# A change to a kernel

A Trainium2 kernel in raw Bass. Each change is traced through the code before it is run; then its result is given, and at the end why.

## The inputs

From the reference program:

~~~python
D_MODEL = 1024
BATCH = 1
SEQ = 512
DEPTH = 2
HEAD_DIM = 64
ATTN_HEADS = 8
ATTN_KV_HEADS = 2
ATTN_GROUP = ATTN_HEADS // ATTN_KV_HEADS
WINDOW = 128
ATTN_BLOCK = 128
ROPE_THETA = 10000.0
RET_HEADS = 4
RET_DK = 64
RET_DV = 64
RET_CHUNK = 128
GLA_HEADS = 4
GLA_DK = 32
GLA_DV = 64
GLA_CHUNK = 64
GLA_GATE_RANK = 16
GLA_GATE_NORMALIZER = 16.0
EPS = 1e-6
ATTN_W = ATTN_HEADS * HEAD_DIM
RET_W = RET_HEADS * RET_DV
GLA_W = GLA_HEADS * GLA_DV
D_MIX = ATTN_W + RET_W + GLA_W
IN_SIZES = (
    ATTN_HEADS * HEAD_DIM, ATTN_KV_HEADS * HEAD_DIM, ATTN_KV_HEADS * HEAD_DIM, ATTN_W,
    RET_HEADS * RET_DK, RET_HEADS * RET_DK, RET_HEADS * RET_DV, RET_W,
    GLA_HEADS * GLA_DK, GLA_HEADS * GLA_DK, GLA_HEADS * GLA_DV, GLA_W,
    GLA_GATE_RANK,
)
D_IN = sum(IN_SIZES)
IN_SPLITS = [int(s) for s in np.cumsum(IN_SIZES)[:-1]]
GRID_W = 64
CTX_LEN = 256
Q_BLOCK = 128
NEG_INF = -1e30
A_Q_HEADS = 8
A_KV_HEADS = 2
A_GROUP = A_Q_HEADS // A_KV_HEADS
B_HEADS = 8
def setup_inputs(seed=0):
    out = dict(first_inputs(seed))
    for name, value in second_inputs(seed + 1).items():
        if name != "x":
            out[name + "_2"] = value
    return out
def setup_inputs(seed=0):
    import zlib
    import numpy as np
    out = dict(_drawn_inputs(seed))
    spreads = {}
    factors = {'b_mod': 2.86,
     'pre_norm_gain': 3.553,
     'post_norm_gain': 6.371,
     'attn_sinks': 8.0,
     'gla_gate_b': 8.0,
     'gla_norm_gain': 8.0,
     'ev_sink_2': 8.0,
     'ev_q_norm_2': 6.237,
     'od_qk_norm_2': 8.0,
     'od_lambda_2': 8.0,
     'od_subln_2': 2.746}
    for name, (base, spread) in spreads.items():
        noise = np.random.default_rng([zlib.crc32(name.encode()), seed]).standard_normal(out[name].shape)
        drawn = base * np.exp(spread * noise) if base else spread * noise
        out[name] = __import__('jax').numpy.asarray(drawn.astype(out[name].dtype))
    for name, factor in factors.items():
        out[name] = (out[name] * factor).astype(out[name].dtype)
    return out
~~~

## The kernel

This version passes the check below. Parts that the changes do not touch are left out, as marked.

~~~python
from contextlib import ExitStack
import math
import numpy as np
import concourse.bass as bass
from concourse import mybir
F32 = mybir.dt.float32
F32R = mybir.dt.float32r
BF16 = mybir.dt.bfloat16
I32 = mybir.dt.int32
U32 = mybir.dt.uint32
ALU = mybir.AluOpType
ACT = mybir.ActivationFunctionType
AX = mybir.AxisListType.X
P = 128
D = 1024
KT = D // P
S = 512
CTX = 256
XT = S // P
CT = CTX // P
TOK = S + CTX
DEPTH = 2
EPS = 1e-6
NEG = -1e30
HALF = 512
# ... lines 26 to 36 left out
    at, cols = 0, {}
# ... lines 38 to 41 left out
STATIC_COLS, STATIC_W = _layout([("ident", P), ("ones", P)])
# ... lines 43 to 57 left out
    src, dst = np.arange(P)[:, None], np.arange(P)[None, :]
# ... lines 59 to 65 left out
    part = np.arange(P)[:, None] // 64
# ... lines 67 to 84 left out
        half = width // 4
# ... lines 86 to 91 left out
        for name, parts in (("cos", cos), ("sin", sin)):
# ... lines 93 to 96 left out
    def __init__(self, sem):
        self.sem, self.planned = sem, 0
    def plan(self, n):
        before = self.planned
        self.planned += n
        return before
class Steps:
    def __init__(self, eng, sem):
        self.eng, self.sem, self.n = eng, sem, 0
    def mark(self, ins):
        self.n += 1
        ins.then_inc(self.sem, 1)
        return self.n
    def chain(self, ins):
        self.eng.wait_ge(self.sem, self.mark(ins))
def build(nc, a, out):
    with ExitStack() as ctx:
        base = (nc.sbuf_base + 31) // 32 * 32
        room = nc.sbuf_usable_end - base
        place = [0]
        def at(name, shape, dt, offset):
            assert offset + int(np.prod(shape[1:])) * mybir.dt.size(dt) <= room, (name, offset)
            return nc.alloc_sbuf_tensor_at(name, shape, dt, offset=base + offset)
        def static(name, shape, dt=F32):
            t = at(name, shape, dt, place[0])
            place[0] += (int(np.prod(shape[1:])) * mybir.dt.size(dt) + 31) // 32 * 32
            return t
        def region(start):
            where = [start]
            def take(name, shape, dt=F32):
                t = at(name, shape, dt, where[0])
                where[0] += (int(np.prod(shape[1:])) * mybir.dt.size(dt) + 31) // 32 * 32
                return t
            take.where = where
            return take
        def signal(name):
            return Signal(ctx.enter_context(nc.semaphore(name)))
        ps = ctx.enter_context(nc.psum_tensor("ps", [P, 8, HALF], F32))
        X = static("x_tokens", [P, XT + CT, D])
        ht_at = place[0]
        HT = static("h_transposed", [P, 2, KT, TOK], F32R)
# ... lines 138 to 141 left out
        aux_at = place[0]
# ... lines 143 to 145 left out
        gate_rows = static("gate_rows", [P, 4, D])
        mod_cols = static("mod_columns", [P, 8, KT, 2])
        c_raw = static("c_raw", [P, 3, KT])
# ... lines 149 to 155 stand in the diff
        identb = static("ident_bf16", [P, P], BF16)
        window = static("window_bf16", [P, 2 * P], BF16)
        small_at, SMALL = place[0], 5696
        arena = small_at + SMALL
        ident = con[:, slice(*STATIC_COLS["ident"])]
        ones = con[:, slice(*STATIC_COLS["ones"])]
# ... lines 162 to 174 stand in the diff
        w_hi_ready, w_lo_ready, w_used = signal("w_hi_ready"), signal("w_lo_ready"), signal("w_used")
        phase_done = signal("phase_done")
        out_landed = signal("out_landed")
        dve_step, act_step, pool_step = signal("dve_step"), signal("act_step"), signal("pool_step")
        units_done = {"act": 0, "pool": 0, "pe": 0}
        phases_done = {"pe": 0, "act": 0, "dve": 0, "pool": 0}
        def phase_end(eng, name):
            phases_done[name] += 1
# ... lines 183 to 189 stand in the diff
        stream = []
        ring = {"weight": [], "mod": []}
        def ring_slot(sp, kind):
            u = len(stream)
            if u >= 4:
                before, n = stream[u - 4]
                sp.wait_ge((w_lo_ready if before == "weight" else mod_unit).sem, n + 1)
# ... lines 197 to 203 left out
        def weights_high(act, k, n):
            i = units_done["act"]
            units_done["act"] += 1
            u = ring["weight"][i]
            act.wait_ge(w_landed[u % 4].sem, 16 * (u // 4 + 1))
            if i >= 2:
                act.wait_ge(w_used.sem, i - 1)
            act.activation(w_hi[:, i % 2, 0:k * n], w_raw[:, u % 4, 0:k * n], ACT.Copy).then_inc(w_hi_ready.sem, 1)
        def weights_low(pool, k, n):
            i = units_done["pool"]
            units_done["pool"] += 1
            u = ring["weight"][i]
            pool.wait_ge(w_hi_ready.sem, i + 1)
            pool.tensor_tensor(w_lo[:, i % 2, 0:k * n], w_raw[:, u % 4, 0:k * n],
                               w_hi[:, i % 2, 0:k * n].bitcast(F32), ALU.subtract).then_inc(w_lo_ready.sem, 1)
# ... lines 219 to 228 left out
        mod_unit, mod_summed, mod_turned, mod_kept = (signal(n) for n in ("mod_unit", "mod_summed", "mod_turned", "mod_kept"))
        mod_ready = signal("mod_bias_cleared")
        turns_before = []
        class ModJob:
# ... lines 233 to 288 left out
            def turn(self, pe):
                pe.wait_ge(mod_summed.sem, self.k + 1)
                for r in range(self.turns):
                    m = self.turn0 + r
                    if m >= 2:
                        pe.wait_ge(mod_kept.sem, m - 1)
# ... lines 295 to 302 left out
            def keep(self, act):
# ... lines 304 to 315 stand in the diff
                    for n, kind, gain, targets in vectors for half in range(2)]
        class Modulation:
            def __init__(self, jobs, other_loads):
                self.jobs, self.other_loads = jobs, other_loads
# ... lines 320 to 333 left out
            def scalar(self, act):
                for job in self.jobs:
# ... lines 336 to 421 stand in the diff
                    weights_high(act, 2, HALF)
# ... lines 423 to 431 left out
        class MixTransposed:
# ... lines 433 to 463 left out
            def vector(self, dve):
                for g, (kt, tiles) in enumerate(self.groups):
# ... lines 466 to 471 left out
                    ins.then_inc(ht_low.sem, 1)
# ... lines 473 to 476 left out
        acc_ready, acc_free = signal("acc_ready"), signal("acc_free")
        class Linear:
            def __init__(self, w, chunks, dst, mods=()):
                self.w, self.chunks, self.dst = w, chunks, dst
                self.mods = list(mods) + [[]] * (len(chunks) - len(mods))
                self.a0 = acc_ready.plan(sum(len(t) - 1 for _, _, t in chunks))
                self.f0 = acc_free.plan(sum(len(t) for _, _, t in chunks))
# ... lines 484 to 494 stand in the diff
                            jobs[0].load(sp, q)
# ... lines 496 to 498 left out
            def scalar(self, act):
                before = []
                for c, ((c0, n, tiles), jobs) in enumerate(zip(self.chunks, self.mods)):
                    steps = self.beside["act"].get(c, [])
                    for q in range(4):
                        if c or q >= 2:
# ... lines 505 to 510 stand in the diff
                    before = jobs
                for job in before:
                    job.keep(act)
# ... lines 514 to 523 stand in the diff
                    for q in range(4):
# ... lines 525 to 528 left out
            def tensor(self, pe):
                first = 0
                for (c0, n, tiles), jobs in zip(self.chunks, self.mods):
                    for q in range(4):
                        w = weights_use(pe, 2, n)
# ... lines 534 to 539 stand in the diff
                                kt = 2 * q + j
                                if first == 0 and i == 0:
                                    wait_features(pe, self.source, kt)
                                ins = matmul3(pe, ps[:, i % 6, 0:n], [HT[:, s, kt, t * P:(t + 1) * P] for s in range(2)],
                                              [w[s][:, j, :] for s in range(2)], start=(kt == 0), stop=(kt == KT - 1))
                            if q == 3 and t != tiles[-1]:
                                ins.then_inc(acc_ready.sem, 1)
                        ins.then_inc(w_used.sem, 1)
# ... lines 548 to 550 left out
                    first += len(tiles)
# ... lines 552 to 597 stand in the diff
                pass
# ... lines 599 to 602 left out
        class Attention:
            TURN_BANK, SUM_BANK = 7, 6
# ... lines 605 to 649 left out
            def wait(self, eng, s, count):
                if count > 0:
                    eng.wait_ge(s.sem, self.b[s] + count)
# ... lines 653 to 814 left out
                    ins = dve.tensor_scalar(x["dst"], sums, self.st[:, 5, r:r + 1], None, ALU.mult)
                elif x["kind"] == "gated":
                    self.wait(dve, s_norm, 2 * s + 2)
                    ins = dve.tensor_tensor(x["dst"], sums, x["other"], ALU.mult)
                else:
                    ins = dve.tensor_copy(x["dst"], sums)
# ... lines 821 to 873 left out
            def square(self, act, s):
                o = self.order[s]
                self.wait(act, s_out, s + 1)
                self.wait(act, s_squared, o)
                act.activation(self.squares[3], self.steps[s]["dst"], ACT.Square, accum_out=self.squares[0][:, o:o + 1]).then_inc(s_squared.sem, 1)
# ... lines 879 to 895 left out
        def turn(srcs):
            return [("turn", s.shape[1], i * P, s) for i, s in enumerate(srcs)]
        class Pieces:
            def __init__(self, groups, pool=None):
                self.groups, self.pool = groups, pool
                self.t0 = made.plan(len(groups))
                self.kept = []
                free = 0
                for g in groups:
                    if "mask" in g or free % 2:
                        s = kept_v
                    else:
                        s = kept_a
                    free += "mask" not in g
                    self.kept.append((s, s.plan(1) + 1))
# ... lines 911 to 942 left out
                            ins = eng.tensor_scalar(dst, src, group["scale"], None, ALU.mult)
# ... lines 944 to 956 left out
            def __init__(self, act=None, dve=None, pool=None, sp=None):
                none = lambda eng: None
                self.scalar, self.vector, self.gpsimd, self.sync = act or none, dve or none, pool or none, sp or none
# ... lines 960 to 962 left out
        f_out, f_added = signal("ffn_out_ready"), signal("ffn_out_added")
# ... lines 964 to 970 stand in the diff
                self.w_in, self.w_out, self.T = w_in, w_out, tiles
# ... lines 972 to 980 left out
                for p, part in enumerate(self.parts):
# ... lines 982 to 984 left out
                    for h in range(2):
                        u += len(part)
                        self.out_unit[p, h] = self.w0 + u
# ... lines 988 to 993 stand in the diff
                for p, part in enumerate(self.parts):
# ... lines 995 to 1017 left out
            def scalar(self, act):
                n, before = self.T * P, None
                w, k = self.segs[0][1], len(self.segs)
                for p, part in enumerate(self.parts):
                    for g in part:
# ... lines 1023 to 1029 left out
                        act.wait_ge(w_used.sem, self.gate_unit[g])
# ... lines 1031 to 1035 left out
                    for i in range(2 * len(part)):
                        weights_high(act, 2, HALF)
                        if i == 1:
                            self.split_hidden(act, before, True)
                            before = None
# ... lines 1041 to 1049 stand in the diff
                    for g in part:
                        if g:
# ... lines 1052 to 1057 left out
                        before = g
                    for i in range(2 * len(part)):
                        weights_low(pool, 2, HALF)
                        if i == 1:
# ... lines 1062 to 1068 stand in the diff
                    for g in part:
                        for _ in range(3 if len(part) == 3 else 4):
                            if units:
                                job, q = units.pop(0)
                                job.sum(dve, q)
                        self.wait(dve, f_silu, g + 1)
                        dve.wait_ge(w_used.sem, self.up_unit[g])
                        self.wait(dve, f_low, 2 * g)
                        for a in range(2):
                            view = lambda z: z[:, a, 0:n].rearrange("p (s w) -> p s w", w=w)
# ... lines 1079 to 1086 stand in the diff
                            else:
                                dve.wait_ge(w_used.sem, self.out_unit[p, h])
                            if p == 0:
                                ins = dve.tensor_copy(y, ps[:, t, :])
                            else:
# ... lines 1092 to 1097 stand in the diff
                    for g in part:
                        for what, free in ((0, f_silu), (4, f_full)):
                            for half in range(2):
                                w = weights_use(pe, 4, GROUP)
                                if half == 0:
                                    self.wait(pe, free, g if free is f_silu else 2 * g)
                                    if what and p and g == part[0] and self.mods[p - 1]:
                                        job = self.mods[p - 1][-1]
                                        pe.wait_ge(mod_kept.sem, job.turn0 + job.turns)
                                for a in range(2):
                                    for s, (c0, n) in enumerate(self.segs):
                                        bank = what + a * k + s
                                        if half == 0 and p and g == part[0] and bank < self.T:
                                            self.wait(pe, f_added, i - self.T + bank + 1)
# ... lines 1112 to 1147 left out
        take = region(arena)
# ... lines 1149 to 1154 left out
        turns = at("turns", [P, XT, 2, 64], F32, take.where[0] - 2 * XT * 2 * 64 * 4 - 640 * 4)
        angle = at("angle", [P, XT, 2, 64], F32, aux_at)
        take = region(aux_at)
# ... lines 1158 to 1187 left out
        take = region(ht_at)
# ... lines 1189 to 1197 left out
        take = region(ht_at)
# ... lines 1199 to 1207 left out
        take = region(levels_at)
# ... lines 1209 to 1214 left out
        schedule = []
# ... lines 1216 to 1223 left out
            def sp(eng):
                for dst, src in early:
                    eng.dma_start(dst, src, allow_slow_non_contiguous=True).then_inc(early_landed.sem, 16)
# ... lines 1227 to 1289 left out
            def sp(eng):
                if l:
                    sp_waits_phase(eng, barrier)
                for dst, src in small_loads:
                    eng.dma_start(dst, src, allow_slow_non_contiguous=True).then_inc(load_in.sem, 16)
# ... lines 1295 to 1313 left out
                def step(eng):
                    eng.wait_ge(sines_ready.sem, 3)
                    linear.wait_copied(eng, chunk)
                    for t in range(XT):
                        x = P1[:, t, c0:c1]
                        dve_s.chain(rotate(eng, dve_s, x, x, cos1[:, t, which], sin1[:, t, which], (c1 - c0) // 64, 1, 32, rope_tmp_one))
                return step
            def silu_columns(c0, n, chunk, t):
                def step(eng):
                    linear.wait_copied(eng, chunk)
                    x = P1[:, t, c0:c0 + n]
                    eng.activation(x, x, ACT.Silu)
# ... lines 1326 to 1476 left out
            def __init__(self):
                n = len(LEVELS)
                self.b = {s: s.plan(n) for s in (g_sub, g_ref, g_fac, g_ql, g_kl)}
                self.b[g_mm], self.b[g_cp] = g_mm.plan(n + 1), g_cp.plan(n + 1)
            def wait(self, eng, s, n):
                if n > 0:
                    eng.wait_ge(s.sem, self.b[s] + n)
# ... lines 1484 to 1545 left out
        take = region(arena)
# ... lines 1547 to 1552 left out
        take = region(ht_at)
        rope_p2 = at("rope_tmp_pool_two", [P, 64], F32, EV_END)
        latent_junk = at("latent_squares", [P, 384], F32, EV_END + 4 * 64)
        take = region(ht_at)
# ... lines 1557 to 1560 left out
        take = region(ht_at)
# ... lines 1562 to 1567 left out
        take = region(arena)
        PO = take("proj_odd", [P, XT + CT, OD_IN])
        rope_tmp_odd = take("rope_tmp_odd", [P, 640])
        take = region(ht_at)
# ... lines 1572 to 1602 left out
            def sp(eng):
                sp_waits_phase(eng, barrier)
                for dst, src in small_loads:
                    eng.dma_start(dst, src, allow_slow_non_contiguous=True).then_inc(load_in.sem, 16)
# ... lines 1607 to 1748 left out
        def layer_odd():
            g = lambda i: a["norm_g_2"][1, i]
            small_loads = [
                (con2[:, :], a["two"]),
                (qk_gain[:, :, :], a["od_qk_norm_2"][0].partition_broadcast(P)),
# ... lines 1754 to 1765 stand in the diff
                                   lambda t, c0, n: PO[:, t, c0:c0 + n], [[job] for job in jobs]))
            linear = schedule[-1]
            parts = [(t, 0, 10) if t < XT else (t, 8, 10) for t in allt]
            m0, r0 = ms_ready.plan(1), rstd_ready.plan(4)
            def lambda_sums(eng):
                eng.wait_ge(load_in.sem, loaded)
# ... lines 1772 to 1774 left out
                eng.tensor_reduce(lam_sum[:, :], lam_prod[:, :, :], AX, ALU.add).then_inc(lambda_summed.sem, 1)
# ... lines 1776 to 1790 left out
                def step(eng):
                    c = slice(15 * i, 15 * i + 15)
                    eng.wait_ge(ms_ready.sem, m0 + 1)
                    eng.tensor_tensor(headr[:, c], headms[:, c], half64[:, c], ALU.pow).then_inc(rstd_ready.sem, 1)
# ... lines 1795 to 1808 left out
            def rotate_diff(c0, chunk):
                def step(eng):
                    linear.wait_copied(eng, chunk)
                    for t in xt:
# ... lines 1813 to 1818 stand in the diff
            groups = []
# ... lines 1820 to 1855 left out
        schedule.append(Work(act=lambda eng: eng.wait_ge(x_landed.sem, 16 * XT)))
# ... lines 1857 to 1920 left out
~~~

## The check

Each version is built for the chip and then run in the instruction-level simulator with its race detector on. The run must end, and the outputs must be finite and agree with the reference within bounds. A version can fail by a data race, a semaphore race, a deadlock, NaN or inf, wrong values, a read of memory that it has not written, or a refusal by the build. The simulator fills memory that was never written with NaN and refuses most reads of bytes that still belong to an earlier tile.

## Change 1, to the kernel above

~~~diff
--- before.py
+++ after.py
@@ -149,7 +149,7 @@
         c_act = static("c_act", [P, 2, KT, 2])
         mod_bias = static("mod_bias", [P, 2, HALF])
         mod_gain = static("mod_gain", [P, HALF])
-        sumsq = static("sumsq", [P, 2, 8])
+        sumsq = static("sumsq", [P, 3, 8])
         meansq = static("meansq", [P, 2, 8])
         rstd = static("rstd", [P, 32])
         minus_half = static("minus_half", [P, 32])
@@ -162,13 +162,17 @@
         mod_acc_aux = at("mod_acc_aux", [P, 2, 2, HALF], F32, aux_at + 2 * D * 2)
         mod_acc_gates = at("mod_acc_gates", [P, 2, 2, HALF], F32, gate_rows_at)
         take = region(arena)
-        xn = take("x_normed", [P, XT + CT, D])
-        junk = take("square_junk", [P, D])
-        h_full = take("h_full", [P, 2, HALF])
+        take("y_room", [P, XT + CT, D])
+        square_junk = take("square_junk", [P, D])
+        h_full = take("h_full", [P, 4, HALF])
+        row_scales = take("row_scales", [P, XT + CT, P])
+        y_junk = take("y_square_junk", [P, HALF])
+        ffn_y_junk = at("ffn_y_square_junk", [P, HALF], F32, aux_at)
+        ffn_square_junk = at("ffn_square_junk", [P, D], F32, aux_at + D * 4)
+        ffn_row_scales = at("ffn_row_scales", [P, XT + CT, P], F32, aux_at + 2 * D * 4)
         take = region(arena)
         Y = take("y_tokens", [P, XT + CT, D])
         act_t = take("ffn_hidden", [P, 2, 6, TOK], F32R)
-        res_junk = at("residual_junk", [P, D], F32, arena + (XT + CT) * D * 4)
         dve_s = act_s = pool_s = None
         load_in = signal("inputs_landed")
         w_landed = [signal(f"w_landed{i}") for i in range(4)]
@@ -183,7 +187,9 @@
             eng.drain().then_inc(phase_done.sem, 1)
             eng.wait_ge(phase_done.sem, 4 * phases_done[name])
         def flows(phase):
-            return isinstance(phase, (NormTransposed, MixTransposed)) or isinstance(phase, FirstWeights) or (isinstance(phase, Residual) and not phase.last)
+            if isinstance(phase, (Linear, FeedForward)):
+                return phase.residual is not None
+            return isinstance(phase, (NormTransposed, MixTransposed, FirstWeights)) or (isinstance(phase, Residual) and not phase.last)
         def sp_waits_phase(sp, n):
             assert not (n and flows(schedule[n - 1]))
             sp.wait_ge(phase_done.sem, 4 * sum(not flows(p) for p in schedule[:n]))
@@ -304,12 +310,14 @@
                 for r in range(self.turns):
                     m = self.turn0 + r
                     act.wait_ge(mod_turned.sem, m + 1)
+                    root = 1.0 if self.kind == "shift" else D ** 0.5
                     if self.kind == "gate":
-                        ins = act.activation(gate_rows[:, self.targets[r], self.half * HALF:(self.half + 1) * HALF], ps[:, 6 + m % 2, :], ACT.Copy)
+                        ins = act.activation(gate_rows[:, self.targets[r], self.half * HALF:(self.half + 1) * HALF], ps[:, 6 + m % 2, :],
+                                             ACT.Copy, scale=root)
                     else:
                         n = len(self.conds)
                         ins = act.activation(mod_cols[:, self.targets[0], 4 * self.half:4 * self.half + 4, 0:n].rearrange("p j r -> p r j"),
-                                             ps[:, 6 + m % 2, 0:4 * n].rearrange("p (r j) -> p r j", j=4), ACT.Copy)
+                                             ps[:, 6 + m % 2, 0:4 * n].rearrange("p (r j) -> p r j", j=4), ACT.Copy, scale=root)
                     ins.then_inc(mod_kept.sem, 1)
         def mod_jobs(w, bias, vectors, conds, acc):
             return [ModJob(w, bias, kind, gain, conds, targets, half, n * D + half * HALF, acc)
@@ -336,86 +344,127 @@
                     job.keep(act)
             def gpsimd(self, pool):
                 pass
-        sq_ready, ms_ready, rstd_ready, xn_ready = (signal(n) for n in ("squares_ready", "meansq_ready", "rstd_ready", "xn_ready"))
+        sq_ready, ms_ready, rstd_ready, scales_ready = (signal(n) for n in ("squares_ready", "meansq_ready", "rstd_ready", "row_scales_ready"))
         ht_turned, ht_high, ht_full, ht_low = (signal(n) for n in ("ht_turned", "ht_high", "ht_full", "ht_low"))
+        ht_turned_ctx = signal("ht_turned_ctx")
         def wait_features(pe, source, kt):
             pe.wait_ge(ht_low.sem, source.g0 + (kt + 1) * len(source.groups) // KT)
         def wait_bank(pe, source, bank):
             if bank in source.bank_done:
                 pe.wait_ge(source.bank_signal.sem, source.bank_done[bank])
-        x_added = signal("x_added")
-        def row_rstd(pool, which, t, squares):
-            pool.wait_ge(sq_ready.sem, squares)
-            ms = meansq[:, which, t:t + 1]
-            pool_s.chain(pool.tensor_scalar(ms, sumsq[:, which, t:t + 1], 1.0 / D, EPS, ALU.mult, ALU.add))
-            pool.tensor_tensor(rstd[:, 8 * which + t:8 * which + t + 1], ms, minus_half[:, 0:1], ALU.pow).then_inc(rstd_ready.sem, 1)
+        x_added, y_squared, y_rstd = signal("x_added"), signal("y_squared"), signal("y_rstd_ready")
         class NormTransposed:
-            def __init__(self, with_ctx, shift, scale, prime, sp=None):
-                self.prime, self.sp = prime, sp
-                self.before = schedule[-1]
-                self.added = self.before.x0 if isinstance(self.before, Residual) else None
+            def __init__(self, with_ctx, shift, scale, prime):
+                self.prime = prime
+                self.host, self.added, self.ahead = None, None, []
                 self.T = XT + (CT if with_ctx else 0)
+                self.order = list(range(self.T))
+                if isinstance(schedule[-1], Residual):
+                    before = schedule[-1]
+                    before.norm, self.host, self.added = self, before.host, before
+                    self.ahead = list(range(before.T, self.T))
+                    self.order = self.ahead + list(range(before.T))
+                ffn = isinstance(self.host, FeedForward)
+                self.junk, self.diag = (ffn_square_junk, ffn_row_scales) if ffn else (square_junk, row_scales)
+                self.place = {t: i for i, t in enumerate(self.order)}
                 self.shift, self.scale = shift, scale
                 self.q0, self.r0 = sq_ready.plan(self.T), rstd_ready.plan(self.T)
-                self.x0 = xn_ready.plan(self.T)
+                self.x0 = scales_ready.plan(self.T)
                 kinds = [(0, range(0, XT)), (1, range(XT, XT + CT))][:1 + with_ctx]
                 self.groups = [(kt, r, tiles) for kt in range(KT) for r, tiles in kinds]
-                self.t0 = ht_turned.plan(len(self.groups))
+                self.t0, self.tc0 = ht_turned.plan(KT), ht_turned_ctx.plan(KT * with_ctx)
                 self.g0 = ht_low.plan(len(self.groups))
                 self.h0 = ht_high.plan(len(self.groups))
                 self.f0 = ht_full.plan(len(self.groups))
-                self.bank_signal = ht_full
-                self.bank_done = {b: self.f0 + len(self.groups) - 8 + b + 1 for b in range(8)}
+                if with_ctx:
+                    x_banks, ctx_banks = [4, 5, 7, 0, 2, 3, 4, 5], [6, 6, 1, 1, 6, 6, 7, 7]
+                    self.spot = {(kt, 0): (x_banks[kt], 0) for kt in range(KT)}
+                    self.spot.update({(kt, 1): (ctx_banks[kt], kt % 2 * CT * P) for kt in range(KT)})
+                else:
+                    self.spot = {(kt, 0): (kt, 0) for kt in range(KT)}
+                self.bank_signal, self.bank_done = ht_full, {}
+                for g, (kt, r, tiles) in enumerate(self.groups):
+                    self.bank_done[self.spot[kt, r][0]] = self.f0 + g + 1
+            def square(self, act, t):
+                if self.added is not None and t not in self.ahead:
+                    act.wait_ge(x_added.sem, self.added.x0 + t + 1)
+                i = self.place[t]
+                if i:
+                    act.wait_ge(sq_ready.sem, self.q0 + i)
+                act.activation(self.junk[:, :], X[:, t, :], ACT.Square, accum_out=sumsq[:, 2, t:t + 1]).then_inc(sq_ready.sem, 1)
+            def factor(self, pool, t):
+                pool.wait_ge(sq_ready.sem, self.q0 + self.place[t] + 1)
+                ms = meansq[:, 1, t:t + 1]
+                pool_s.chain(pool.tensor_scalar(ms, sumsq[:, 2, t:t + 1], D * EPS, None, ALU.add))
+                pool.tensor_tensor(rstd[:, 8 + t:9 + t], ms, minus_half[:, 0:1], ALU.pow).then_inc(rstd_ready.sem, 1)
+            def diagonal(self, act, t):
+                act.wait_ge(rstd_ready.sem, self.r0 + self.place[t] + 1)
+                act.activation(self.diag[:, t, :], ident, ACT.Copy, scale=rstd[:, 8 + t:9 + t]).then_inc(scales_ready.sem, 1)
             def scalar(self, act):
-                for _ in range(2):
-                    weights_high(act, *self.prime)
-                for step in range(self.T + 1):
-                    t = step
-                    if t < self.T:
-                        if self.added is not None and t < self.before.T:
-                            act.wait_ge(x_added.sem, self.added + t + 1)
-                        act.wait_ge(sq_ready.sem, self.q0 + t)
-                        act.activation(junk[:, :], X[:, t, :], ACT.Square, accum_out=sumsq[:, 1, t:t + 1]).then_inc(sq_ready.sem, 1)
-                    t = step - 1
-                    if t >= 0:
-                        act.wait_ge(rstd_ready.sem, self.r0 + t + 1)
-                        act.activation(xn[:, t, :], X[:, t, :], ACT.Copy, scale=rstd[:, 8 + t:9 + t]).then_inc(xn_ready.sem, 1)
+                if self.added is None:
+                    for step in range(self.T + 1):
+                        if step < self.T:
+                            self.square(act, step)
+                        if step == self.T:
+                            weights_high(act, *self.prime)
+                        if step:
+                            self.diagonal(act, step - 1)
+                weights_high(act, *self.prime)
                 for g, (kt, r, tiles) in enumerate(self.groups):
                     n = len(tiles) * P
                     act.wait_ge(ht_full.sem, self.f0 + g + 1)
-                    act.activation(HT[:, 0, kt, tiles[0] * P:tiles[0] * P + n], h_full[:, g % 2, 0:n], ACT.Copy).then_inc(ht_high.sem, 1)
+                    act.activation(HT[:, 0, kt, tiles[0] * P:tiles[0] * P + n], h_full[:, g % 4, 0:n], ACT.Copy).then_inc(ht_high.sem, 1)
             def vector(self, dve):
                 for g, (kt, r, tiles) in enumerate(self.groups):
                     n = len(tiles) * P
-                    dve.wait_ge(ht_turned.sem, self.t0 + g + 1)
-                    if g >= 2:
-                        dve.wait_ge(ht_low.sem, self.g0 + g - 1)
-                    dve.tensor_scalar(h_full[:, g % 2, 0:n], ps[:, g % 8, 0:n], mod_cols[:, self.scale, kt, r:r + 1],
+                    bank, c0 = self.spot[kt, r]
+                    dve.wait_ge((ht_turned_ctx if r else ht_turned).sem, (self.tc0 if r else self.t0) + kt + 1)
+                    if g >= 4:
+                        dve.wait_ge(ht_low.sem, self.g0 + g - 3)
+                    dve.tensor_scalar(h_full[:, g % 4, 0:n], ps[:, bank, c0:c0 + n], mod_cols[:, self.scale, kt, r:r + 1],
                                       mod_cols[:, self.shift, kt, r:r + 1], ALU.mult, ALU.add).then_inc(ht_full.sem, 1)
             def gpsimd(self, pool):
-                weights_low(pool, *self.prime)
-                for t in range(self.T):
-                    row_rstd(pool, 1, t, self.q0 + t + 1)
+                if self.added is None:
+                    for t in range(self.T):
+                        self.factor(pool, t)
                 weights_low(pool, *self.prime)
                 for g, (kt, r, tiles) in enumerate(self.groups):
+                    if g == 2 * len(self.groups) // KT:
+                        weights_low(pool, *self.prime)
                     n = len(tiles) * P
                     hi = HT[:, 0, kt, tiles[0] * P:tiles[0] * P + n]
                     pool.wait_ge(ht_full.sem, self.f0 + g + 1)
                     pool.wait_ge(ht_high.sem, self.h0 + g + 1)
-                    pool.tensor_tensor(HT[:, 1, kt, tiles[0] * P:tiles[0] * P + n], h_full[:, g % 2, 0:n], hi.bitcast(F32),
+                    pool.tensor_tensor(HT[:, 1, kt, tiles[0] * P:tiles[0] * P + n], h_full[:, g % 4, 0:n], hi.bitcast(F32),
                                        ALU.subtract).then_inc(ht_low.sem, 1)
+            def turn(self, pe, t, kts, first, last):
+                pe.wait_ge(scales_ready.sem, self.x0 + self.place[t] + 1)
+                r = int(t >= XT)
+                for kt in kts:
+                    bank, c0 = self.spot[kt, r]
+                    if first:
+                        first(bank)
+                    col = c0 + (t - (XT if r else 0)) * P
+                    ins = pe.matmul(ps[:, bank, col:col + P], X[:, t, kt * P:(kt + 1) * P], self.diag[:, t, :], start=True, stop=True)
+                    if last:
+                        ins.then_inc((ht_turned_ctx if r else ht_turned).sem, 1)
             def tensor(self, pe):
-                for g, (kt, r, tiles) in enumerate(self.groups):
-                    if g >= 8:
-                        pe.wait_ge(ht_full.sem, self.f0 + g - 7)
-                    for i, t in enumerate(tiles):
-                        if kt == 0:
-                            pe.wait_ge(xn_ready.sem, self.x0 + t + 1)
-                        ins = pe.transpose(ps[:, g % 8, i * P:(i + 1) * P], xn[:, t, kt * P:(kt + 1) * P], ident)
-                    ins.then_inc(ht_turned.sem, 1)
+                free = lambda bank: self.host.bank_free(pe, bank) if self.host is not None else None
+                xt, ct = list(range(XT)), list(range(XT, self.T))
+                if not ct:
+                    for t in xt:
+                        self.turn(pe, t, range(KT), free if t == 0 else None, t == xt[-1])
+                    return
+                for tiles, kts in sorted(((xt, range(6)), (ct, range(4))), key=lambda z: self.place[z[0][0]]):
+                    for t in tiles:
+                        self.turn(pe, t, kts, free if t == tiles[0] else None, t == tiles[-1])
+                full = lambda kt, r: pe.wait_ge(ht_full.sem, self.f0 + 2 * kt + r + 1)
+                for tiles, kts, read in ((xt, (6,), [(0, 0)]), (xt, (7,), [(1, 0)]), (ct, (4, 5), [(0, 1), (1, 1)]), (ct, (6, 7), [(2, 0)])):
+                    full(*read[-1])
+                    for t in tiles:
+                        self.turn(pe, t, kts, None, t == tiles[-1])
             def sync(self, sp):
-                if self.sp:
-                    self.sp(sp)
+                pass
         class FirstWeights:
             def scalar(self, act):
                 for _ in range(2):
@@ -484,11 +533,28 @@
                 self.w0 = w_used.plan(4 * len(chunks))
                 self.residual = None
                 self.source = schedule[-1]
-                self.beside = {"dve": {}, "act": {}, "pool": {}}
+                self.beside = {"dve": {}, "act": {}, "pool": {}, "sp": {}}
+            def wait_sums(self, eng, c, i):
+                if i < len(self.chunks[c][2]) - 1:
+                    eng.wait_ge(acc_ready.sem, self.a0 + sum(len(t) - 1 for _, _, t in self.chunks[:c]) + i + 1)
+                else:
+                    eng.wait_ge(w_used.sem, self.w0 + 4 * (c + 1))
+            def bank_free(self, pe, bank):
+                n = sum(len(t) for _, _, t in self.chunks)
+                if bank < 6:
+                    i = max(i for i in range(n) if i % 6 == bank) if bank < n else None
+                    if i is not None:
+                        pe.wait_ge(acc_free.sem, self.f0 + i + 1)
+                        pe.wait_ge(y_squared.sem, self.residual.y0 + i + 1)
+                elif any(self.mods):
+                    job = [job for jobs in self.mods for job in jobs][-1]
+                    pe.wait_ge(mod_kept.sem, job.turn0 + job.turns)
             def wait_copied(self, eng, c):
                 eng.wait_ge(acc_free.sem, self.f0 + sum(len(t) for _, _, t in self.chunks[:c + 1]))
             def sync(self, sp):
-                for (c0, n, tiles), jobs in zip(self.chunks, self.mods):
+                for c, ((c0, n, tiles), jobs) in enumerate(zip(self.chunks, self.mods)):
+                    for step in self.beside["sp"].get(c, []):
+                        step(sp)
                     for q in range(4):
                         weights_load(sp, self.w[q * 256:(q + 1) * 256, c0:c0 + n], 2, n)
                         if len(jobs) == 1:
@@ -505,6 +571,10 @@
                             weights_high(act, 2, n)
                         if q < len(steps):
                             steps[q](act)
+                        if q == 0 and c and self.residual:
+                            for t in tiles:
+                                self.wait_sums(act, 0, t)
+                                self.residual.square(act, 0, t, ps[:, t % 6, 0:n])
                         if q == 1:
                             for job in before:
                                 job.keep(act)
@@ -514,10 +584,10 @@
                 for step in self.beside["act"].get(len(self.chunks), []):
                     step(act)
                 if self.residual:
-                    T = self.residual.T
-                    for t in range(T):
-                        act.wait_ge(acc_free.sem, self.f0 + T + t + 1)
-                        self.residual.square(act, t, res_junk[:, :])
+                    def sums(t):
+                        self.wait_sums(act, 1, t)
+                        return ps[:, (self.residual.T + t) % 6, :]
+                    self.residual.scalar_tail(act, sums)
             def gpsimd(self, pool):
                 for c, (c0, n, tiles) in enumerate(self.chunks):
                     steps = self.beside["pool"].get(c, [])
@@ -534,6 +604,8 @@
                         for i, t in enumerate(tiles, first):
                             if q == 0 and i >= 6:
                                 pe.wait_ge(acc_free.sem, self.f0 + i - 5)
+                                if self.residual:
+                                    pe.wait_ge(y_squared.sem, self.residual.y0 + i - 5)
                             elif q == 0:
                                 wait_bank(pe, self.source, i)
                             for j in range(2):
@@ -552,46 +624,85 @@
                     for job in jobs:
                         job.turn(pe)
             def vector(self, dve):
-                i = ready = 0
+                i = 0
                 for c, ((c0, n, tiles), jobs) in enumerate(zip(self.chunks, self.mods)):
                     for job in jobs:
                         for q in range(4):
                             job.sum(dve, q)
                     for step in self.beside["dve"].get(c, []):
                         step(dve)
-                    for t in tiles:
-                        if t != tiles[-1]:
-                            ready += 1
-                            dve.wait_ge(acc_ready.sem, self.a0 + ready)
+                    if self.residual:
+                        def gated(t, c=c, c0=c0, n=n):
+                            self.wait_sums(dve, c, t)
+                            gate = gate_rows[:, self.residual.gates[t], c0:c0 + n]
+                            dve.tensor_tensor(self.dst(t, c0, n), ps[:, (c * self.residual.T + t) % 6, 0:n], gate, ALU.mult).then_inc(acc_free.sem, 1)
+                        if c:
+                            self.residual.vector_tail(dve, gated)
                         else:
-                            dve.wait_ge(w_used.sem, self.w0 + 4 * (c + 1))
+                            for t in tiles:
+                                gated(t)
+                        continue
+                    for j, t in enumerate(tiles):
+                        self.wait_sums(dve, c, j)
                         dve.tensor_copy(self.dst(t, c0, n), ps[:, i % 6, 0:n]).then_inc(acc_free.sem, 1)
                         i += 1
-        y_gated = signal("y_gated")
         class Residual:
             def __init__(self, gates, last=False):
-                self.gates, self.T, self.last = gates, len(gates), last
-                self.q0, self.r0, self.x0 = sq_ready.plan(self.T), rstd_ready.plan(self.T), x_added.plan(self.T)
-                self.y0 = y_gated.plan(self.T)
-                schedule[-1].residual = self
-            def square(self, act, t, junk):
-                if t:
-                    act.wait_ge(sq_ready.sem, self.q0 + t)
-                act.activation(junk, Y[:, t, :], ACT.Square, accum_out=sumsq[:, 0, t:t + 1]).then_inc(sq_ready.sem, 1)
+                self.gates, self.T, self.last, self.norm = gates, len(gates), last, None
+                self.host = schedule[-1]
+                self.host.residual = self
+                self.junk = ffn_y_junk if isinstance(self.host, FeedForward) else y_junk
+                self.y0, self.x0 = y_squared.plan(2 * self.T), x_added.plan(self.T)
+                self.r0 = y_rstd.plan(self.T)
+            def square(self, act, half, t, src):
+                i = half * self.T + t
+                if i:
+                    act.wait_ge(y_squared.sem, self.y0 + i)
+                act.activation(self.junk[:, :], src, ACT.Square, accum_out=sumsq[:, half, t:t + 1]).then_inc(y_squared.sem, 1)
+            def factor(self, pool, t):
+                pool.wait_ge(y_squared.sem, self.y0 + self.T + t + 1)
+                ms = meansq[:, 0, t:t + 1]
+                pool_s.chain(pool.tensor_scalar(ms, sumsq[:, 0, t:t + 1], sumsq[:, 1, t:t + 1], D * EPS, ALU.add, ALU.add))
+                pool.tensor_tensor(rstd[:, t:t + 1], ms, minus_half[:, 0:1], ALU.pow).then_inc(y_rstd.sem, 1)
+            def add(self, dve, t):
+                dve.wait_ge(y_rstd.sem, self.r0 + t + 1)
+                dve.scalar_tensor_tensor(out=X[:, t, :], in0=Y[:, t, :], scalar=rstd[:, t:t + 1], in1=X[:, t, :],
+                                         op0=ALU.mult, op1=ALU.add).then_inc(x_added.sem, 1)
+            def vector_tail(self, dve, second_half, gate=None):
+                for step in range(self.T + 1):
+                    if step < self.T:
+                        second_half(step)
+                    if step:
+                        if gate:
+                            gate(step - 1)
+                        self.add(dve, step - 1)
+            def scalar_tail(self, act, second_half):
+                norm = self.norm
+                for t in norm.ahead if norm else []:
+                    norm.square(act, t)
+                for step in range(self.T + 2):
+                    if step < self.T:
+                        self.square(act, 1, step, second_half(step))
+                    if norm and step == 0:
+                        for t in norm.ahead:
+                            norm.diagonal(act, t)
+                    if norm and step == self.T:
+                        weights_high(act, *norm.prime)
+                    if norm and 0 <= step - 1 < self.T:
+                        norm.square(act, step - 1)
+                    if norm and step >= 2:
+                        norm.diagonal(act, step - 2)
             def gpsimd(self, pool):
-                for t in range(self.T):
-                    row_rstd(pool, 0, t, self.q0 + t + 1)
+                norm = self.norm
+                for t in norm.ahead if norm else []:
+                    norm.factor(pool, t)
+                for step in range(self.T + 1):
+                    if step < self.T:
+                        self.factor(pool, step)
+                    if norm and step:
+                        norm.factor(pool, step - 1)
             def vector(self, dve):
-                for step in range(self.T + 1):
-                    t = step
-                    if t < self.T:
-                        dve.tensor_tensor(Y[:, t, :], Y[:, t, :], gate_rows[:, self.gates[t], :], ALU.mult).then_inc(y_gated.sem, 1)
-                    t = step - 1
-                    if t >= 0:
-                        dve.wait_ge(y_gated.sem, self.y0 + t + 1)
-                        dve.wait_ge(rstd_ready.sem, self.r0 + t + 1)
-                        dve.scalar_tensor_tensor(out=X[:, t, :], in0=Y[:, t, :], scalar=rstd[:, t:t + 1], in1=X[:, t, :],
-                                                 op0=ALU.mult, op1=ALU.add).then_inc(x_added.sem, 1)
+                pass
             def tensor(self, pe):
                 pass
             def scalar(self, act):
@@ -964,7 +1075,6 @@
         GROUP = 256
         GROUPS = FFN // GROUP
         silu_t = at("ffn_silu", [P, 2, TOK], F32, aux_at)
-        ffn_junk = at("ffn_square_junk", [P, D], F32, aux_at + D * 4)
         full_t = at("ffn_full", [P, 2, TOK], F32, aux_at + 2 * TOK * 4)
         class FeedForward:
             def __init__(self, w_in, w_out, tiles, mods=((), (), (), ())):
@@ -988,6 +1098,12 @@
             def wait(self, eng, s, n):
                 if n > 0:
                     eng.wait_ge(s.sem, self.b[s] + n)
+            def bank_free(self, pe, bank):
+                if bank < self.T:
+                    self.wait(pe, f_added, (2 * len(self.parts) - 1) * self.T + bank + 1)
+                elif self.mods[-1]:
+                    job = self.mods[-1][-1]
+                    pe.wait_ge(mod_kept.sem, job.turn0 + job.turns)
             def mod_units(self, p):
                 return [(job, q) for job in self.mods[p] for q in range(4)]
             def sync(self, sp):
@@ -1041,9 +1157,14 @@
                         if i == len(part) + 1:
                             for job in self.mods[p]:
                                 job.keep(act)
+                last = (2 * len(self.parts) - 2) * self.T
                 for t in range(self.T):
-                    self.wait(act, f_added, (2 * len(self.parts) - 1) * self.T + t + 1)
-                    self.residual.square(act, t, ffn_junk[:, :])
+                    self.wait(act, f_added, last + t + 1)
+                    self.residual.square(act, 0, t, Y[:, t, 0:HALF])
+                def sums(t):
+                    self.wait(act, f_added, last + self.T + t + 1)
+                    return Y[:, t, HALF:D]
+                self.residual.scalar_tail(act, sums)
             def gpsimd(self, pool):
                 before = None
                 for part in self.parts:
@@ -1062,7 +1183,7 @@
                             self.split_hidden(pool, before, False)
                             before = None
             def vector(self, dve):
-                w, k, i = self.segs[0][1], len(self.segs), 0
+                w, k = self.segs[0][1], len(self.segs)
                 n = self.T * P
                 for p, part in enumerate(self.parts):
                     units = self.mod_units(p)
@@ -1079,8 +1200,8 @@
                             dve.tensor_tensor(view(full_t), ps[:, 4 + a * k:4 + (a + 1) * k, 0:w], view(silu_t), ALU.mult)\
                                .then_inc(f_full.sem, 1)
                     for h in range(2):
-                        for t in range(self.T):
-                            i += 1
+                        def add(t, p=p, h=h):
+                            i = (2 * p + h) * self.T + t + 1
                             y = Y[:, t, h * HALF:(h + 1) * HALF]
                             if t < self.T - 1:
                                 self.wait(dve, f_out, i - (2 * p + h))
@@ -1092,6 +1213,18 @@
                                 self.wait(dve, f_added, i - 2 * self.T)
                                 ins = dve.tensor_tensor(y, y, ps[:, t, :], ALU.add)
                             ins.then_inc(f_added.sem, 1)
+                        def gate(t, h=h):
+                            z = slice(h * HALF, (h + 1) * HALF)
+                            dve.wait_ge(y_squared.sem, self.residual.y0 + h * self.T + t + 1)
+                            dve.tensor_tensor(Y[:, t, z], Y[:, t, z], gate_rows[:, self.residual.gates[t], z], ALU.mult)
+                        if part is self.parts[-1] and h:
+                            self.residual.vector_tail(dve, add, gate)
+                            continue
+                        for t in range(self.T):
+                            add(t)
+                        if part is self.parts[-1]:
+                            for t in range(self.T):
+                                gate(t)
             def tensor(self, pe):
                 k, i = len(self.segs), 0
                 for p, part in enumerate(self.parts):
@@ -1754,12 +1887,12 @@
                 (lam_in[:, :, :], a["od_lambda_2"][0].partition_broadcast(P)),
                 (sub_gain[:, :], a["od_subln_2"][0].rearrange("(p o) -> p o", o=1)),
             ]
-            barrier, loaded = len(schedule) - 1, load_in.plan(16 * len(small_loads)) + 16 * len(small_loads)
+            before, loaded = schedule[-1], load_in.plan(16 * len(small_loads)) + 16 * len(small_loads)
             def sp(eng):
-                sp_waits_phase(eng, barrier)
+                eng.wait_ge(x_added.sem, before.x0 + before.T)
                 for dst, src in small_loads:
                     eng.dma_start(dst, src, allow_slow_non_contiguous=True).then_inc(load_in.sem, 16)
-            schedule.append(NormTransposed(True, 4, 5, (2, HALF), sp))
+            schedule.append(NormTransposed(True, 4, 5, (2, HALF)))
             allt, xt = range(XT + CT), range(XT)
             jobs = mods_two(1, [(2, "gate", g(1), [0]), (5, "gate", g(3), [2])], 1)
             schedule.append(Linear(a["od_w_in_2"][0], [(0, 512, xt), (512, 256, allt), (768, 512, xt), (1280, 512, allt), (1792, 512, allt)],
@@ -1813,6 +1946,7 @@
                         x = PO[:, t, c0:c0 + HALF]
                         dve_s.chain(rotate(eng, dve_s, x, x, *tables(64, t), 8, 2, 16, rope_tmp_odd))
                 return step
+            linear.beside["sp"] = {1: [sp]}
             linear.beside["act"] = {2: [lambda_exp]}
             linear.beside["dve"] = {1: [lambda_sums], 2: [head_squares], 3: [lambda_total, rotate_diff(768, 2)], 4: [norm_heads, rotate_diff(1280, 3)]}
             linear.beside["pool"] = {3: [head_rstd(i) for i in range(4)]}
~~~

### Trace

1. The hunks in order.
 - `sumsq` grows from 2x8 to 3x8 floats. Arena names become `y_room`, `square_junk`, `h_full` (4 slots), `row_scales`, `y_junk`, plus three `ffn_*` buffers in aux. `res_junk` goes.
 - `flows` is now true for a Linear or FeedForward that has a residual.
 - `keep` scales non-shift modulations by `D ** 0.5`.
 - NormTransposed uses matmuls of X by a diagonal, new bank spots and `ht_turned_ctx`. `xn` and `y_gated` go; `y_squared` and `y_rstd` come.
 - Linear gets `wait_sums`, `bank_free`, a beside "sp" entry, and DVE gating straight from PSUM.
 - Residual work moves into the tails of its host. FeedForward gets `gate`, `add` and `sums`.
 - The odd layer's small loads move to chunk 1 of its Linear.

2. Arithmetic. Before: `(sum/D + EPS)^-0.5`. Now: `(sum + D*EPS)^-0.5`, which is smaller by sqrt(D). The factor returns through `scale=root` on the scale columns and gate rows; shift keeps 1.0. The diagonal matmul gives out[feature, token] = X[token, feature] * rstd[token]. The Residual squares are taken of ungated sums, from PSUM in Linear and before `gate` in FeedForward. Values agree.

3. Space. From `arena` the new takes are 24576 + 4096 + 8192 + 3072 + 2048 = 41984 bytes. Y plus `act_t` already needs 24576 + 36864 = 61440. No new limit is reached. `ffn_row_scales` ends at aux + 11264, inside `full_t`, which ends at aux + 12288.

4. Do the aux buffers meet live data? `silu_t` and `full_t` feed the hidden split. ACT writes `ffn_y_junk` only after `f_added` for the last part's first half, so after matmuls that consumed all of that part's hidden units. The next Linear's `job.sum` may use aux, but it follows `norm.vector` on DVE, whose final `ht_turned_ctx` wait comes after the PE reads of the diagonals. Closed.

5. Signal order, T=4, norm T=6. `order` = [4,5,0,1,2,3]. ACT squares 4 and 5 first; Pool factors 4 and 5, then `factor(0)`, and at step 1 `norm.factor(0)`. The ACT diagonals for 4 and 5 come at step 0 and the rest at step-2. Places 0 to 5 match in `sq_ready`, `rstd_ready` and `scales_ready`. Two primes occur on ACT (step T, then `norm.scalar`) and two on Pool (before the groups and at g=4 of 16). No cycle.

6. Banks. Linear T=4 has n=8. Bank 0's last item is i=6 and the wait is `acc_free` and `y_squared` at 7; bank 2's is i=2. With T=6, bank 4 has i=10. These match `half*T+t`. In the norm, x kt=6 reuses bank 4 after group 0 and kt=7 reuses bank 5 after group 2. ctx kt=4,5 reuse bank 6 after group 3. ctx kt=6,7 use bank 7 after group 4, the x kt=2 reader. Bytes are ordered.

7. Is access ordered by bank as well as by byte? For the last ctx tile, kt=0 increments `ht_turned_ctx`, then PE writes kt=1 into columns 256 and up of bank 6 while DVE may read columns 0 to 255. In Linear, DVE `gated` and ACT `square` both read `ps[:, bank]` after the same `wait_sums`, with no edge between them. The Trainium skill's PSUM page says two engines on one bank and quadrant collide, reads against reads included. This is a possible fault, dependent on how the simulator treats banks.

8. The odd layer's loads. SP reaches the chunk 1 step after chunk 0's four weight and four mod loads. The last mod load waits for the mod unit four slots back, a DVE sum after `norm.vector`. So the norm's reads of aux are over before `con2` lands. The other `sp_waits_phase` callers have their `barrier` lines left out, so their assert is not judged.

9. The Residual's Y. The old code marked the gating `.then_inc(y_gated.sem, 1)` and, one step later on the same engine, ran `dve.wait_ge(y_gated.sem, self.y0 + t + 1)` before reading Y. Both are removed. In FeedForward the final h=1 tail runs, for step=1:
 - `add(1)`, which increments `f_added`;
 - `gate(0)`: waits `y_squared` at y0+T+1, then `dve.tensor_tensor(Y[:, t, z], Y[:, t, z], ...)`, with no increment;
 - `self.add(dve, 0)`: waits `y_rstd` at r0+1, then reads `in0=Y[:, t, :]`.
 Does the `y_rstd` wait imply that `gate(0)` is complete? Its chain is ACT `square(1,0)` to `y_squared`, to Pool `factor(0)`, to `y_rstd`. ACT waited on `f_added` of the sum, before `gate(0)`. Nothing in the chain starts from `gate(0)`, so the wait may already be met while `gate(0)` is writing. Y columns 512 to 1023 are written and read with no edge. The h=0 gates are covered, because later `f_added` increments on DVE follow them.

10. Same question for Linear, c=1, T=6. DVE issues gated(0), gated(1), waits `y_rstd` 1, then adds tile 0. gated(0) increments `acc_free`, but who waits on it? PE item i waits for i-5, so item 6 (t=0, c=1) waits for `acc_free` 1, an earlier item. ACT's square(1,0) waits for PE and for its own earlier squares. `y_rstd` 1 therefore says nothing of gated(0), item 6. Trip t=3 repeats it: item 9 against `y_rstd` 4. The last trip has add(5) directly behind gated(5).

11. Could engine order alone close it? The Trainium skill's Vector page says the DRAIN does not make a same-engine read-after-write safe: the tail of a just-written tile reads stale, and a semaphore or one intervening DVE op removes that. At gate(t)/add(t) in FeedForward, and at the last tile of Linear, no op intervenes. The kernel's own style agrees: `chain` on Pool and DVE, and `self.wait(dve, f_added, i - 2 * self.T)` before DVE rereads its own Y even 2T adds later.

12. Other same-engine pairs. ACT junk rewrites wait on `sq_ready` or `y_squared`. Pool `ms` is chained. FeedForward `gate` reads a Y half that ACT has already squared, behind `f_added`. All are covered. Only the write of gated Y lost its edge.

13. Ranking. The missing edge on Y between gating and `scalar_tensor_tensor` exists on every residual, first in the first Linear that carries one, and is visible to a race detector whatever the timing. The bank sharing of step 7 is a second, less certain fault of the same class. Deadlock, space and arithmetic traced clean. The forecast is a data race on Y.

Verdict before the run: it fails with a data race (chance of passing: 27 in 100).

### Result

The version failed with a data race.

~~~text
PsumBankConflict: PSUM bank conflict (core 0): Activation READ(ps) and the earlier DVE READ(ps) both use PSUM bank 0, partitions 0-31, and nothing orders them: the earlier instruction is DVE instruction #401 and engine Activation is only synchronized with DVE instructions through #400.
Prior Instruction I-18312 : DVE TensorTensor wait:S[acc_ready]>=22 out=[dt.float32@y_tokens_78_set:[[6144, 128], [1, 512]]] in=[dt.float32@ps_set:[[4096, 128], [1, 512]], dt.float32@gate_rows_56_set:[[4096, 128], [1, 512]]] op=AluOpType.mult  update:S[acc_free]++1
Current Instruction I-14596 : ACT Activation wait:S[acc_ready]>=22 out=[dt.float32@y_square_junk_74_set:[[512, 128], [1, 512]], dt.float32@sumsq_62_set:[[24, 128], [1, 1]]] in=[dt.float32@ps_set:[[4096, 128], [1, 512]], 0, 1, 0] func=ActivationFunctionType.Square  update:S[y_squared]++1
~~~

## Trying a fix

Steps 7 and 9 to 11 found the faults: ACT `square` (I-14596) and DVE `gated` (I-18312, #401) both wait for `acc_ready` 22, then read bank 0 unordered. A wait of `square` on `acc_free` also orders Linear's Y; `gate` and the shared ctx banks need their own edges.

~~~diff
--- before.py
+++ after.py
@@ -419,5 +419,6 @@
                     n = len(tiles) * P
                     bank, c0 = self.spot[kt, r]
-                    dve.wait_ge((ht_turned_ctx if r else ht_turned).sem, (self.tc0 if r else self.t0) + kt + 1)
+                    turned = self.tc0 + kt // 2 * 2 + 2 if r else self.t0 + kt + 1
+                    dve.wait_ge((ht_turned_ctx if r else ht_turned).sem, turned)
                     if g >= 4:
                         dve.wait_ge(ht_low.sem, self.g0 + g - 3)
@@ -574,5 +575,5 @@
                         if q == 0 and c and self.residual:
                             for t in tiles:
-                                self.wait_sums(act, 0, t)
+                                act.wait_ge(acc_free.sem, self.f0 + t + 1)
                                 self.residual.square(act, 0, t, ps[:, t % 6, 0:n])
                         if q == 1:
@@ -586,5 +587,5 @@
                 if self.residual:
                     def sums(t):
-                        self.wait_sums(act, 1, t)
+                        act.wait_ge(acc_free.sem, self.f0 + self.residual.T + t + 1)
                         return ps[:, (self.residual.T + t) % 6, :]
                     self.residual.scalar_tail(act, sums)
@@ -1217,5 +1218,5 @@
                             z = slice(h * HALF, (h + 1) * HALF)
                             dve.wait_ge(y_squared.sem, self.residual.y0 + h * self.T + t + 1)
-                            dve.tensor_tensor(Y[:, t, z], Y[:, t, z], gate_rows[:, self.residual.gates[t], z], ALU.mult)
+                            dve_s.chain(dve.tensor_tensor(Y[:, t, z], Y[:, t, z], gate_rows[:, self.residual.gates[t], z], ALU.mult))
                         if part is self.parts[-1] and h:
                             self.residual.vector_tail(dve, add, gate)
~~~

Each square now follows its gating read, so `y_rstd` also implies the gated Y. `chain` supplies the FeedForward edge, and a ctx read waits for both matmul groups of its bank. No cycle arises: PE issues both groups of a pair before any wait on their reads, and `gated` never waits for ACT. The run stopped in the first residual Linear, so a later fault, such as a buffer reuse across flowing phases in left-out code, may still show. Chance of passing: 66 in 100.

The patched version passed the check.

The run confirms that the patched version passes as a whole, though not on a chip; no hunk ran alone. The patch cures the reported fault and gives up the overlap of the two readers on one tile's sums. The try's "`gated` never waits for ACT" holds only of its own wait: PE's sums wait for ACT's weights and for earlier squares, and `gated` comes behind an `add` that waits for `y_rstd`. No cycle follows, because each square so awaited belongs to an earlier sum. `chain` also holds DVE after each `h=0` gate, more order than needed, since later `f_added` increments cover those. PE's `acc_free` waits beside `y_squared` are now redundant. The forecast's "The run stopped in the first residual Linear" rests on left-out chunk lists.

## Why change 1 failed

The deciding rule is on the Trainium skill's PSUM page and in the message: two engines on one bank and quadrant collide, reads against reads included, and a shared wait on PE orders neither reader against the other. Before the change ACT squared Y in SBUF after an `acc_free` wait, so the two never shared a bank.

On a chip an overlap raises `PSUM_COLLISION` and mostly returns wrong data, so a chip can be harmed too.

The trace in hindsight. The forecast of a data race was right, but by another cause: step 7 names the reported pair, yet step 13 ranks it "a second, less certain fault" behind Y. It is the one reported first. Step 10 is false in "add(5) directly behind gated(5)": `vector_tail` issues gated(5), add(4), add(5). Step 11 repeats it with "at the last tile of Linear, no op intervenes"; add(4) intervenes. The missing Y edges of steps 9 and 10 stand in the failing code, but no message shows them, and no run tested them alone. The patched version has neither: `chain` waits for each `gate`, and in Linear the new `acc_free` wait reaches `y_rstd`. Step 7's ctx bank sharing is also ordered there, through the paired `ht_turned_ctx` wait. Steps 4 and 8 lean on left-out lines.

To carry over. When a change lets a second engine use a PSUM bank and quadrant that another engine uses, check that their accesses are ordered against each other, two reads included, because a shared wait on the producer orders neither.
